# A change to a kernel

A Trainium2 kernel in raw Bass. Each change is traced through the code before it is run; then its result is given, and at the end why.

## The inputs

From the reference program:

~~~python
D_MODEL = 1024
BATCH = 1
SEQ = 1024
DEPTH = 1
N_META = 16
MIX_WIDTH = D_MODEL
ATTN_WIDTH = MIX_WIDTH // 2
POOL_WIDTH = MIX_WIDTH - ATTN_WIDTH
ATTN_HEAD_DIM = 64
ATTN_HEADS = ATTN_WIDTH // (2 * ATTN_HEAD_DIM)
ATTN_VALUE_DIM = 2 * ATTN_HEAD_DIM
POOL_WINDOWS = (2, 4, 8, 16)
POOL_GROUPS = len(POOL_WINDOWS)
POOL_GROUP_DIM = POOL_WIDTH // POOL_GROUPS
IN_WIDTH = 3 * ATTN_WIDTH + POOL_WIDTH
N_EXPERTS = 16
EXPERT_CAPACITY_FACTOR = 2
D_FF = 2048
ROPE_THETA = 10000.0
Q_BLOCK = 128
EPS = 1e-6
kernel_name = "hymba_diffattn_pool_ecmoe_block"
_drawn_inputs = setup_inputs
def setup_inputs(seed: int = 0) -> dict:
    key = jax.random.key(seed)
    ks = jax.random.split(key, 20)
    f32 = jnp.float32
    nrm = lambda k, shape, s: jax.random.normal(k, shape, f32) * s
    gain = lambda k, shape: 1.0 + 0.01 * jax.random.normal(k, shape, f32)
    return {
        "x": nrm(ks[0], (BATCH, SEQ, D_MODEL), 1.0),
        "meta_tokens": nrm(ks[1], (N_META, D_MODEL), 1.0),
        "ln1_g": gain(ks[2], (DEPTH, D_MODEL)),
        "w_in": nrm(ks[3], (DEPTH, D_MODEL, IN_WIDTH), D_MODEL ** -0.5),
        "q_norm_g": gain(ks[4], (DEPTH, ATTN_HEAD_DIM)),
        "k_norm_g": gain(ks[5], (DEPTH, ATTN_HEAD_DIM)),
        "lambda_q1": nrm(ks[6], (DEPTH, ATTN_HEAD_DIM), 0.1),
        "lambda_k1": nrm(ks[7], (DEPTH, ATTN_HEAD_DIM), 0.1),
        "lambda_q2": nrm(ks[8], (DEPTH, ATTN_HEAD_DIM), 0.1),
        "lambda_k2": nrm(ks[9], (DEPTH, ATTN_HEAD_DIM), 0.1),
        "subln_g": gain(ks[10], (DEPTH, ATTN_VALUE_DIM)),
        "pool_w": nrm(ks[11], (DEPTH, POOL_GROUPS, POOL_GROUP_DIM, POOL_GROUP_DIM), POOL_GROUP_DIM ** -0.5),
        "pool_scale": gain(ks[12], (DEPTH, POOL_WIDTH)),
        "w_out": nrm(ks[13], (DEPTH, MIX_WIDTH, D_MODEL), MIX_WIDTH ** -0.5),
        "ln2_g": gain(ks[14], (DEPTH, D_MODEL)),
        "w_router": nrm(ks[15], (DEPTH, D_MODEL, N_EXPERTS), D_MODEL ** -0.5),
        "w_gate": nrm(ks[16], (DEPTH, N_EXPERTS, D_MODEL, D_FF), D_MODEL ** -0.5),
        "w_up": nrm(ks[17], (DEPTH, N_EXPERTS, D_MODEL, D_FF), D_MODEL ** -0.5),
        "w_down": nrm(ks[18], (DEPTH, N_EXPERTS, D_FF, D_MODEL), D_FF ** -0.5),
    }
def setup_inputs(seed=0):
    import zlib
    import numpy as np
    out = dict(_drawn_inputs(seed))
    spreads = {}
    factors = {'ln1_g': 4.781,
     'q_norm_g': 8.0,
     'k_norm_g': 7.616,
     'lambda_q1': 11.607,
     'lambda_k2': 22.328,
     'subln_g': 64.0,
     'pool_scale': 21.987,
     'ln2_g': 18.195}
    for name, (base, spread) in spreads.items():
        noise = np.random.default_rng([zlib.crc32(name.encode()), seed]).standard_normal(out[name].shape)
        drawn = base * np.exp(spread * noise) if base else spread * noise
        out[name] = __import__('jax').numpy.asarray(drawn.astype(out[name].dtype))
    for name, factor in factors.items():
        out[name] = (out[name] * factor).astype(out[name].dtype)
    return out
~~~

## The kernel

This version passes the check below. Parts that the changes do not touch are left out, as marked.

~~~python
from contextlib import ExitStack
import numpy as np
# ... lines 3 to 8 stand in the diff
ALU = mybir.AluOpType
AX = mybir.AxisListType
P = 128
D = 1024
SEQ = 1024
META = 16
L = SEQ + META
KD = D // P
NT = -(-L // P)
HEADS = 4
DH = 64
DV = 2 * DH
GROUPS = 4
WINDOWS = (2, 4, 8, 16)
E = 16
FF = 2048
CAP = 2 * L // E
CAPX = CAP - P
EPS = 1e-6
LAM_INIT = 0.2
SCALE = DH ** -0.5
ROWS = [min(P, L - P * t) for t in range(NT)]
OFF = (0, 348, 694)
WID = (348, 346, 346)
CHS, CHW = 346, 348
LS = 3 * CHW
KEY0 = [OFF[c] + P * j for c in range(3) for j in range(3)]
KEYS = [(P, P, WID[c] - 2 * P)[j] for c in range(3) for j in range(3)]
KPOS = [CHW * c + OFF[c] - CHS * c + P * j for c in range(3) for j in range(3)]
PADW = 8
# ... lines 39 to 45 stand in the diff
C_SIN = C_COS + L
C_END = C_SIN + L
def constants():
    c = np.zeros((P, C_END), np.float32)
    p = np.arange(P)
# ... lines 51 to 62 left out
    ang = t.astype(np.float32)[None, :] * freq[p % half][:, None]
    c[:, C_COS:C_COS + L] = np.cos(ang)
    c[:, C_SIN:C_SIN + L] = np.sin(ang) * np.where(p % DH < half, -1.0, 1.0)[:, None]
    return c
def block_kernel(nc, x, meta_tokens, ln1_g, w_in, q_norm_g, k_norm_g, lambda_q1, lambda_k1,
                 lambda_q2, lambda_k2, subln_g, pool_w, pool_scale, w_out, ln2_g, w_router,
                 w_gate, w_up, w_down, consts, out):
    sums = nc.dram_tensor("sums", [L, D], F32, kind="Internal").ap()
# ... lines 71 to 86 stand in the diff
            part = region[:, at:at + n]
            return part.rearrange("p (a b) -> p a b", **how) if how else part
        def xt(t):
            return ring[:, 4 * SLOT + t * D:4 * SLOT + (t + 1) * D] if t < NT - 1 else v_r[:, 0:D]
        hT = mix_r[:, :].rearrange("p (k t) -> p k t", k=KD)
        w_in_sb = [slot(s).rearrange("p (k n) -> p k n", k=KD) for s in range(4)]
        qT = cut(qk_r, 0, HEADS * L, a=HEADS)
# ... lines 94 to 107 left out
        hx = [cut(qk_r, i * D, D) for i in (0, 1)]
        h2 = [cut(qk_r, (2 + i) * D, D) for i in (0, 1)]
        hn = [cut(qk_r, (4 + i) * D, D) for i in (0, 1)]
        hnT = [cut(qk_r, (6 + i) * D, D, a=KD) for i in (0, 1)]
        g2 = trig_r[:, 0:D]
        affT = trig_r[0:E, D:D + L]
        lgT = tmp_r[0:E, 0:NT * P]
# ... lines 115 to 127 stand in the diff
        swap = cst[:, C_SWAP:C_SWAP + P]
        dv_mean = cst[:, C_ONE:C_ONE + P]
        edge = cst[:, C_EDGE:C_COS].rearrange("p (g c) -> p g c", g=GROUPS)
        poolw = sb("poolw", [P, GROUPS, P])
        wr = sb("wr", [P, KD, E])
        g1 = sb("g1", [P, KD])
        gq = sb("gq", [P, 2])
# ... lines 135 to 151 left out
        gcur = sb("gcur", [P, 2])
        PS = ctx.enter_context(nc.psum_tensor("PS", [P, 8, 512], F32))
        def two_banks(b, rows=P):
            return PS[0:rows, b:b + 2, :].rearrange("p b n -> p (b n)")
# ... lines 156 to 158 left out
        s_wout = sem("s_wout")
        eps_set, pad_set = sem("eps_set"), sem("pad_set")
        ssq, var_ready, std_ready, xs_ready, xtr, hT_ready = (
            sem(n) for n in ("ssq", "var_ready", "std_ready", "xs_ready", "xtr", "hT_ready"))
        proj_done, proj_taken, ms_done, sw_done, rt_ready, qk_ready, sq_ready = (
            sem(n) for n in ("proj_done", "proj_taken", "ms_done", "sw_done", "rt_ready", "qk_ready",
                             "sq_ready"))
        dve_chain, pool_chain, pads_set, win_ready, pool_d = (
            sem(n) for n in ("dve_chain", "pool_chain", "pads_set", "win_ready", "pool_d"))
        lam_dot, lam_exp, lam_ready = sem("lam_dot"), sem("lam_exp"), sem("lam_ready")
        scores, nb_ready, exp_done, diff_ready, tr_done, tr_taken, b7_done, b7_taken = (
            sem(n) for n in ("scores", "nb_ready", "exp_done", "diff_ready", "tr_done", "tr_taken",
                             "b7_done", "b7_taken"))
        osq, oms, ort, o_ready = sem("osq"), sem("oms"), sem("ort"), sem("o_ready")
        s_hx = [sem("s_hx0"), sem("s_hx1")]
        wo_done, h2_ready, ssq2, var2, std2, hn_ready, hn_tr, hnT_ready, rout_done, lgT_ready = (
            sem(n) for n in ("wo_done", "h2_ready", "ssq2", "var2", "std2", "hn_ready", "hn_tr",
                             "hnT_ready", "rout_done", "lgT_ready"))
        s_sums, s_table = [sem("s_sums0"), sem("s_sums1")], [sem("s_table0"), sem("s_table1")]
# ... lines 178 to 189 stand in the diff
        pool_left = [(g, c) for g in range(GROUPS) for c in range(3)]
        for s in range(1, STEPS + 1):
            if (s - 1) % 3 == 2:
                b7.append((s, "pv", (s - 1) // 3))
            elif pool_left:
                b7.append((s, "pool", pool_left.pop(0)))
        assert not pool_left
# ... lines 197 to 200 left out
        def _(sp):
            sp.dma_start(cst[:], consts[:, 0:C_COS]).then_inc(s_cst, 16)
            for t in range(NT):
                if t == 0:
                    sp.dma_start(xt(0)[0:META, :], meta_tokens).then_inc(s_x[0], 16)
                    sp.dma_start(xt(0)[META:P, :], x[0, 0:P - META, :]).then_inc(s_x[0], 16)
# ... lines 207 to 209 left out
            with nc.allow_non_contiguous_dma(reason="small parameters"):
                sp.dma_start(g1[:], ln1_g.rearrange("o (k p) -> p (o k)", p=P)).then_inc(s_par, 16)
                for m in range(2):
                    at = slice(DH * m, DH * m + DH)
                    sp.dma_start(gq[at, 0:1], q_norm_g.rearrange("o p -> p o")).then_inc(s_par, 16)
                    sp.dma_start(gq[at, 1:2], k_norm_g.rearrange("o p -> p o")).then_inc(s_par, 16)
                sp.dma_start(sg[:, 0:1], subln_g.rearrange("o p -> p o")).then_inc(s_par, 16)
                sp.dma_start(psc[:], pool_scale.rearrange("o (g p) -> p (o g)", p=P)).then_inc(s_par, 16)
            for j in range(4):
                sp.dma_start(w_in_sb[j], w_in[0].rearrange("(k p) n -> p k n", p=P)[:, :, 512 * j:512 * j + 512]
                             ).then_inc(s_win[j], 16)
                if j == 0:
                    sp.dma_start(trig_r[:], consts[:, C_COS:C_END]).then_inc(s_trig, 16)
                if j == 1:
                    with nc.allow_non_contiguous_dma(reason="small parameters"):
                        for n, v in enumerate((lambda_q1, lambda_k1, lambda_q2, lambda_k2)):
                            sp.dma_start(lamv[:, n, :], v[0, :].partition_broadcast(P)).then_inc(s_lam, 16)
                        sp.dma_start(poolw[:], pool_w[0].rearrange("g c d -> c g d")).then_inc(s_par, 16)
                        sp.dma_start(wr[:], w_router[0].rearrange("(k p) e -> p k e", p=P)).then_inc(s_par, 16)
            sp.wait_ge(proj_done, 24)
            for half in range(2):
                sp.dma_start(w_out_sb[half], w_out[0].rearrange("(k p) n -> p k n", p=P)[:, :, 512 * half:512 * half + 512]
# ... lines 232 to 263 stand in the diff
                    sp.wait_ge(h2_ready, t - 1)
                if t == 0:
                    sp.dma_start(hx[0][0:META, :], meta_tokens).then_inc(s_hx[0], 16)
                    sp.dma_start(hx[0][META:P, :], x[0, 0:P - META, :]).then_inc(s_hx[0], 16)
                else:
                    a = P * t - META
                    sp.dma_start(hx[b][0:ROWS[t], :], x[0, a:a + ROWS[t], :]).then_inc(s_hx[b], 16)
            load_hx(0)
            load_hx(1)
            for t in range(NT):
                R = ROWS[t]
                if t + 2 < NT:
                    load_hx(t + 2)
                sp.wait_ge(h2_ready, t + 1)
                sp.dma_start(sums[P * t:P * t + R, :], h2[t % 2][0:R, :]).then_inc(s_sums[t % 2], 16)
# ... lines 279 to 287 stand in the diff
            sp.wait_ge(s_scatx, 16 * E)
            sp.dma_start(out[0], sums[META:L, :]).then_inc(s_out, 16)
            sp.wait_ge(s_out, 16)
        @block.gpsimd
        def _(pool):
# ... lines 293 to 299 left out
            for g in range(GROUPS):
                pool.memset(pbuf[:, g, 0:PADW], 0.0).then_inc(pads_set, 1)
                pool.memset(pbuf[:, g, PADW + L:LP], 0.0).then_inc(pads_set, 1)
            pool.wait_ge(pads_set, 2 * GROUPS)
            n = 0
            for g in range(GROUPS):
                pool.wait_ge(proj_taken, 33 + 3 * (g + 1))
                src = pbuf[:, g, :]
                for lv in range(g + 1):
                    reach = 2 ** g - 2 ** lv if lv else 2 ** g - 1
                    lo, hi = PADW - reach, PADW + L + reach
                    a, b = (1, 0) if lv == 0 else (2 ** (lv - 1), 2 ** (lv - 1))
                    if lv == 0 and g:
                        pool.wait_ge(pool_d, g)
                    dst = lev[n % 2]
# ... lines 315 to 317 left out
                    src = dst
                    n += 1
                ins.then_inc(win_ready, 1)
            def gather(e):
                pool.tensor_copy(gidx[:, 0:1], idx[:, 0, bass.ds(e, 1)]).then_inc(gidx_set, 1)
                pool.tensor_copy(gidx[0:CAPX, 1:2], idx[0:CAPX, 1, bass.ds(e, 1)]).then_inc(gidx_set, 1)
                pool.wait_ge(gidx_set, 2)
                pool.indirect_dma_start(xg, None, table, bass.IndirectOffsetOnAxis(ap=gidx[:, 0:1], axis=0)
                                        ).then_inc(s_gath, 16)
                pool.indirect_dma_start(xgx, None, table, bass.IndirectOffsetOnAxis(ap=gidx[0:CAPX, 1:2], axis=0)
                                        ).then_inc(s_gathx, 16)
                pool.sem_clear(gidx_set)
            def scatter(e, first):
# ... lines 331 to 337 stand in the diff
                pool.indirect_dma_start(sums, bass.IndirectOffsetOnAxis(ap=sidx[:, 0:1], axis=0), y_sb, None,
                                        compute_op=ALU.add).then_inc(s_scat, 16)
                pool.indirect_dma_start(sums, bass.IndirectOffsetOnAxis(ap=sidx[0:CAPX, 1:2], axis=0), yx_sb, None,
                                        compute_op=ALU.add).then_inc(s_scatx, 16)
                pool.sem_clear(sidx_set)
# ... lines 343 to 359 stand in the diff
        @block.scalar
        def _(act):
            act.wait_ge(eps_set, 1)
            def root1(t):
# ... lines 364 to 374 left out
            def rope_root(i):
# ... lines 376 to 378 left out
                W = WID[i % 3]
# ... lines 380 to 408 left out
            def exps(s, m):
# ... lines 410 to 414 left out
                act.activation(p.rearrange("p (c t) -> p c t", c=3), PS[0:R, 3 * m:3 * m + 3, 0:CHW], ACT.Exp, bias=nb[0:R, s % 2, m:m + 1],
                               scale=SCALE, accum_out=zs[0:R, s % 2, 0, m:m + 1]).then_inc(exp_done, 1)
# ... lines 417 to 424 left out
            def take_b7(s):
                if s not in b7_of:
                    return
                n, kind, what = b7_of[s]
# ... lines 429 to 433 left out
                else:
                    g, c = what
                    act.activation(mixT[:, HEADS + g, OFF[c]:OFF[c] + WID[c]], PS[:, 7, 0:WID[c]], ACT.Identity,
                                   scale=psc[:, g:g + 1]).then_inc(b7_taken, 1)
# ... lines 438 to 445 left out
            def o_root(j):
# ... lines 447 to 449 left out
                W = WID[j % 3]
# ... lines 451 to 460 left out
            def take_hn(t):
# ... lines 462 to 465 left out
                act.activation(hnT[t % 2][:, :, 0:R], two_banks(4).rearrange("p (k r) -> p k r", k=KD)[:, :, 0:R],
                               ACT.Copy).then_inc(hnT_ready, 1)
                act.wait_ge(rout_done, t + 1)
                act.activation(lgT[:, P * t:P * t + R], PS[0:E, 6, 0:R], ACT.Copy).then_inc(lgT_ready, 1)
# ... lines 470 to 476 left out
                act.wait_ge(var2, t + 1)
                act.activation(st2[0:R, 2, t:t + 1], st2[0:R, 1, t:t + 1], ACT.Sqrt).then_inc(std2, 1)
                if t:
                    take_hn(t - 1)
# ... lines 481 to 510 stand in the diff
            def link(ins):
                steps[0] += 1
                ins.then_inc(dve_chain, 1)
                dve.wait_ge(dve_chain, steps[0])
            def scale_rows(t):
# ... lines 516 to 518 left out
                dve.tensor_scalar(xt(t)[0:R, :], xt(t)[0:R, :], st[0:R, 3, t:t + 1], None, ALU.mult).then_inc(xs_ready, 1)
            def take_xt(t):
                R = ROWS[t]
                dve.wait_ge(xtr, t + 1)
                for b in range(2):
                    gain = g1[:, 4 * b:4 * b + 4].unsqueeze(2).broadcast_to([P, 4, R])
                    dve.tensor_tensor(hT[:, 4 * b:4 * b + 4, P * t:P * t + R],
                                      PS[:, 2 * (t % 2) + b, :].rearrange("p (k r) -> p k r", k=4)[:, :, 0:R],
                                      gain, ALU.mult).then_inc(hT_ready, 1)
# ... lines 528 to 547 left out
            for i in range(24):
                n, c = i // 3, i % 3
                W = WID[c]
                at = slice(OFF[c], OFF[c] + W)
                dst = (qT, kT)[n % 2][:, n // 2, at]
# ... lines 553 to 598 left out
            for j in range(12):
                h, c = j // 3, j % 3
                W = WID[c]
                part = mixT[:, h, OFF[c]:OFF[c] + W]
# ... lines 603 to 608 left out
            for t in range(NT):
# ... lines 610 to 620 left out
                dve.scalar_tensor_tensor(out=hn[b][0:R, :], in0=h2[b][0:R, :], scalar=st2[0:R, 3, t:t + 1],
                                         in1=g2[0:R, :], op0=ALU.mult, op1=ALU.mult).then_inc(hn_ready, 1)
# ... lines 623 to 625 left out
            dve.tensor_tensor(lg, lp, sm[:, 0, :].unsqueeze(2).broadcast_to([P, NT, E]), ALU.subtract).then_inc(lg_sub, 1)
# ... lines 627 to 629 left out
            dve.tensor_tensor(lg, lg, sm[:, 2, :].unsqueeze(2).broadcast_to([P, NT, E]), ALU.mult).then_inc(aff_ready, 1)
# ... lines 631 to 637 left out
                    link(dve.match_replace(affT, best, affT, -1.0))
            dve.tensor_copy(mif, mi).then_inc(ids_ready, 1)
            dve.wait_ge(ids_tr, 1)
# ... lines 641 to 700 stand in the diff
            for t in range(NT):
                R = ROWS[t]
                pe.wait_ge(xs_ready, t + 1)
                if t >= 2:
                    pe.wait_ge(hT_ready, 2 * (t - 1))
                for k in range(KD):
# ... lines 707 to 709 left out
            def stats(i):
                W = WID[i % 3]
# ... lines 712 to 753 left out
            def score(s, m):
# ... lines 755 to 758 left out
                at = slice(DH * m, DH * m + DH)
# ... lines 760 to 763 left out
            def transposes(s):
                R = ROWS[s % NT]
                pe.wait_ge(diff_ready, s + 1)
                for b in range(3):
                    if s or b:
                        pe.wait_ge(tr_taken, 3 * s + b)
                    for kt in range(3 * b, 3 * b + 3):
                        at = 2 * LS * (s % 2) + KPOS[kt]
# ... lines 772 to 774 left out
            def use_b7(s):
                if s not in b7_of:
                    return
                n, kind, what = b7_of[s]
# ... lines 779 to 803 left out
            for j in range(12):
                W = WID[j % 3]
# ... lines 806 to 826 left out
            for t in range(NT):
# ... lines 828 to 834 left out
                ins.then_inc(wo_done, 1)
# ... lines 836 to 845 left out
            for t in range(NT):
                ins = pe.transpose(PS[0:E, t // 4, (t % 4) * P:(t % 4) * P + P], lg[:, t, :], ident)
            ins.then_inc(aff_tr, 1)
            pe.wait_ge(ids_ready, 1)
# ... lines 850 to 933 stand in the diff
    import numpy as _np
    import concourse.bacc as _bacc
    from concourse import mybir as _mybir
# ... lines 937 to 946 left out
~~~

## The check

Each version is built for the chip and then run in the instruction-level simulator with its race detector on. The run must end, and the outputs must be finite and agree with the reference within bounds. A version can fail by a data race, a semaphore race, a deadlock, NaN or inf, wrong values, a read of memory that it has not written, or a refusal by the build. The simulator fills memory that was never written with NaN and refuses most reads of bytes that still belong to an earlier tile. The race detector takes semaphore waits and drains, with what follows from them, as order. Queue order serves between TensorE's matmuls and transposes, except in the row-tile case below; on another engine it does not order a compute instruction's write after an earlier compute instruction's read, whatever the distance. It also counts as data races, when nothing orders them, two engines on one PSUM bank and 32-partition quadrant, reads included; two matmuls from different row tiles of one tiling mode into one bank and quadrant; and two Pool instructions in which different Q7 cores both read or both write the same 16 partitions, the cores being counted from each operand's start partition. A wait on an engine's compute instruction covers its earlier compute instructions. Most reads of SBUF or PSUM bytes last written under another tensor's name are refused, padding included.

## Change 1, to the kernel above

~~~diff
--- before.py
+++ after.py
@@ -3,6 +3,8 @@
 import concourse.bass as bass
 from concourse import mybir
 F32 = mybir.dt.float32
+F32R = mybir.dt.float32r
+BF16 = mybir.dt.bfloat16
 U32 = mybir.dt.uint32
 I32 = mybir.dt.int32
 ACT = mybir.ActivationFunctionType
@@ -39,7 +41,12 @@
 LP = L + 2 * PADW
 ROUNDS = -(-CAP // 8)
 SLOT = 8 * 512
-JB = FF // 512
+FT = FF // P
+RAW, CUT = 4, 3
+CG, CD = FF // 256, D // 256
+CH = CG + CD
+TILES = 2 * CH
+SMALL = 204160
 C_ID, C_BLK, C_SWAP, C_ONE = 0, P, 2 * P, 3 * P
 C_EDGE = 4 * P
 C_COS = C_EDGE + GROUPS * 16
@@ -71,16 +78,17 @@
     table = nc.dram_tensor("table", [L, D], F32, kind="Internal").ap()
     ctx = ExitStack()
     with ctx:
-        def sb(name, shape, dt=F32):
-            return ctx.enter_context(nc.sbuf_tensor(name, shape, dt))
         def sem(name):
             return ctx.enter_context(nc.semaphore(name))
-        ring = sb("ring", [P, 6 * SLOT])
-        mix_r = sb("mix_r", [P, KD * L])
-        qk_r = sb("qk_r", [P, 2 * HEADS * L])
-        v_r = sb("v_r", [P, NT * HEADS * DV])
-        trig_r = sb("trig_r", [P, 2 * L])
-        tmp_r = sb("tmp_r", [P, 9 * CHW])
+        base = -(-nc.sbuf_base // 64) * 64
+        def at(name, offset, shape, dt=F32):
+            return nc.alloc_sbuf_tensor_at(name, [P] + shape, dt, offset=base + offset)
+        ring = at("ring", 0, [6 * SLOT])
+        mix_r = at("mix_r", 98304, [KD * L])
+        qk_r = at("qk_r", 131584, [2 * HEADS * L])
+        v_r = at("v_r", 164864, [NT * HEADS * DV])
+        trig_r = at("trig_r", 183296, [2 * L])
+        tmp_r = at("tmp_r", 191616, [9 * CHW])
         def slot(s):
             return ring[:, s * SLOT:(s + 1) * SLOT]
         def cut(region, at, n, **how):
@@ -115,13 +123,32 @@
         lg = cut(tmp_r, NT * P, NT * E, a=NT)
         mv, mif, mi = (tmp_r[0:E, at:at + 8 * ROUNDS] for at in (1500, 1700, 1900))
         mi = mi.bitcast(U32)
-        xT = cut(mix_r, 0, KD * CAP, a=KD)
-        yT = cut(mix_r, KD * CAP, KD * CAP, a=KD)
-        aff = cut(mix_r, 2 * KD * CAP, 8 * CAP)
-        act_T = aff.rearrange("p (b f c) -> p b f c", b=2, f=4)
-        silu = [cut(mix_r, 3 * KD * CAP + i * CAP, CAP) for i in (0, 1)]
-        xg, xgx = v_r[:, 0:D], v_r[0:CAPX, D:2 * D]
-        y_sb, yx_sb = v_r[:, 2 * D:3 * D], v_r[0:CAPX, 3 * D:4 * D]
+        raw = [at(f"raw{i}", i * 4 * SLOT, [SLOT]) for i in range(RAW)]
+        w_hi = [at(f"w_hi{i}", (RAW + i) * 4 * SLOT, [SLOT], F32R) for i in range(CUT)]
+        w_lo = [at(f"w_lo{i}", (RAW + CUT) * 4 * SLOT + i * 2 * SLOT, [SLOT], BF16) for i in range(CUT)]
+        place = [(RAW + CUT) * 4 * SLOT + CUT * 2 * SLOT]
+        def next_at(name, shape, dt=F32):
+            here = place[0]
+            place[0] += -(-int(np.prod(shape)) * (2 if dt == BF16 else 4) // 32) * 32
+            return at(name, here, shape, dt)
+        x_hl = next_at("x_hl", [KD, 2 * CAP], F32R)
+        x_bf = next_at("x_bf", [KD, CAP], BF16)
+        a_hl = next_at("a_hl", [FT, 2 * CAP], F32R)
+        a_bf = next_at("a_bf", [FT, CAP], BF16)
+        low_sum = [next_at(f"low_sum{i}", [2, CAP]) for i in (0, 1)]
+        gu = [next_at(f"gu{i}", [2, 2, CAP]) for i in (0, 1)]
+        silu = [next_at(f"silu{i}", [2, CAP]) for i in (0, 1)]
+        act_f = [next_at(f"act_f{i}", [2, CAP]) for i in (0, 1)]
+        ypart = [next_at(f"ypart{i}", [CAP]) for i in (0, 1)]
+        yT = next_at("yT", [KD, CAP])
+        xg_r, xgx_r, y_r, yx_r = (next_at(n, [D]) for n in ("xg", "xgx", "y", "yx"))
+        xg, xgx, y_sb, yx_sb = xg_r[:, :], xgx_r[0:CAPX, :], y_r[:, :], yx_r[0:CAPX, :]
+        assert place[0] <= SMALL
+        nc_rest = [SMALL]
+        def sb(name, shape, dt=F32):
+            here = nc_rest[0]
+            nc_rest[0] += -(-int(np.prod(shape[1:])) * 4 // 32) * 32
+            return nc.alloc_sbuf_tensor_at(name, shape, dt, offset=base + here)
         cst = sb("cst", [P, C_COS])
         ident = cst[:, C_ID:C_ID + P]
         blk_mean = cst[:, C_BLK:C_BLK + P]
@@ -178,12 +205,14 @@
         lg_tr, lg_sub, lg_exp, aff_ready, aff_tr, ids_ready, ids_tr, route_ready = (
             sem(n) for n in ("lg_tr", "lg_sub", "lg_exp", "aff_ready", "aff_tr", "ids_ready",
                              "ids_tr", "route_ready"))
-        s_w = [sem(f"s_w{i}") for i in range(6)]
-        gidx_set, s_gath, s_gathx, xg_tr, xT_ready = (
-            sem(n) for n in ("gidx_set", "s_gath", "s_gathx", "xg_tr", "xT_ready"))
-        gu_done, silu_ready, act_ready, down_done, yT_ready, y_tr, y_taken, gcur_set = (
-            sem(n) for n in ("gu_done", "silu_ready", "act_ready", "down_done", "yT_ready", "y_tr",
-                             "y_taken", "gcur_set"))
+        s_w = [[sem(f"s_w{i}{h}") for h in (0, 1)] for i in range(RAW)]
+        gidx_set, s_gath, s_gathx, xg_tr, xh_ready, xl_ready = (
+            sem(n) for n in ("gidx_set", "s_gath", "s_gathx", "xg_tr", "xh_ready", "xl_ready"))
+        hi_ready, lo_ready, tile_done, part_ready, gu_ready, silu_ready, ahi_ready = (
+            sem(n) for n in ("hi_ready", "lo_ready", "tile_done", "part_ready", "gu_ready", "silu_ready",
+                             "ahi_ready"))
+        a_pool, a_mul, a_dve, ypart_ready, y_ready, y_tr, y_taken, gcur_set = (
+            sem(n) for n in ("a_pool", "a_mul", "a_dve", "ypart_ready", "y_ready", "y_tr", "y_taken", "gcur_set"))
         sidx_set, s_scat, s_scatx, s_out = (sem(n) for n in ("sidx_set", "s_scat", "s_scatx", "s_out"))
         STEPS = HEADS * NT
         b7 = []
@@ -232,32 +261,24 @@
                              ).then_inc(s_wout, 16)
             sp.wait_ge(qk_ready, 24)
             sp.dma_start(g2, ln2_g[0, :].partition_broadcast(P)).then_inc(s_g2, 16)
-            def load(e, j, kind):
-                one = bass.ds(e, 1)
-                s = 3 * (j % 2) + kind
-                if kind < 2:
-                    w = (w_gate, w_up)[kind][0].rearrange("e (k p) f -> e p k f", p=P)[one, :, :, 512 * j:512 * j + 512]
-                    dst = slot(s).rearrange("p (k n) -> p k n", k=KD)
-                    src = w.rearrange("e p k f -> p (e k) f")
-                else:
-                    w = w_down[0][one, 512 * j:512 * j + 512, :].rearrange("e (k p) n -> e p k n", p=P)
-                    dst = slot(s).rearrange("p (k n) -> p k n", k=4)
-                    src = w.rearrange("e p k n -> p (e k) n")
-                sp.dma_start(dst, src).then_inc(s_w[s], 16)
-            def load_expert(e, js=range(JB)):
-                for j in js:
-                    sp.wait_ge(gu_done, 16 * e + 4 * j - 4)
-                    load(e, j, 0)
-                    load(e, j, 1)
-                    sp.wait_ge(down_done, 4 * e + j - 1)
-                    load(e, j, 2)
-            sp.wait_ge(b7_taken, [n for n, (_, k, _) in enumerate(b7) if k == "pool"][-1] + 1)
-            sp.wait_ge(pool_d, GROUPS)
-            load(0, 1, 1)
-            load(0, 1, 2)
+            def load(e, c):
+                one, s = bass.ds(e, 1), c % RAW
+                for h in range(2):
+                    if c < CG:
+                        w = (w_gate, w_up)[h][0].rearrange("e (k p) f -> e p k f", p=P)
+                        src = w[one, :, :, 256 * c:256 * c + 256]
+                    else:
+                        w = w_down[0].rearrange("e (k p) n -> e p k n", p=P)
+                        src = w[one, :, 8 * h:8 * h + 8, 256 * (c - CG):256 * (c - CG) + 256]
+                    sp.dma_start(raw[s][:, 2048 * h:2048 * h + 2048].rearrange("p (k n) -> p k n", k=8),
+                                 src.rearrange("e p k n -> p (e k) n")).then_inc(s_w[s][h], 16)
+            def load_expert(e, cs=range(CH)):
+                for c in cs:
+                    sp.wait_ge(lo_ready, TILES * e + 2 * (c - RAW) + 2)
+                    load(e, c)
             sp.wait_ge(b7_done, len(b7))
-            load(0, 0, 2)
-            load(0, 1, 0)
+            load(0, 2)
+            load(0, 3)
             def load_hx(t):
                 b = t % 2
                 if t >= 2:
@@ -279,9 +300,9 @@
                 sp.wait_ge(hn_ready, t + 1)
                 sp.dma_start(table[P * t:P * t + R, :], hn[t % 2][0:R, :]).then_inc(s_table[t % 2], 16)
             sp.wait_ge(wo_done, NT)
-            load(0, 0, 0)
-            load(0, 0, 1)
-            load_expert(0, (2, 3))
+            load(0, 0)
+            load(0, 1)
+            load_expert(0, range(RAW, CH))
             with sp.Fori(1, E) as e:
                 load_expert(e)
             sp.wait_ge(s_scat, 16 * E)
@@ -331,7 +352,7 @@
                 if not first:
                     pool.wait_ge(s_scat, 16 * e)
                     pool.wait_ge(s_scatx, 16 * e)
-                pool.wait_ge(y_taken, 3 * e + 3)
+                pool.wait_ge(y_taken, 2 * e + 2)
                 pool.tensor_copy(sidx[:, 0:1], idx[:, 0, bass.ds(e, 1)]).then_inc(sidx_set, 1)
                 pool.tensor_copy(sidx[0:CAPX, 1:2], idx[0:CAPX, 1, bass.ds(e, 1)]).then_inc(sidx_set, 1)
                 pool.wait_ge(sidx_set, 2)
@@ -343,17 +364,34 @@
             for s in (*s_table, *s_sums):
                 pool.wait_ge(s, 16 * (NT // 2 + (s in (s_table[0], s_sums[0]))))
             pool.wait_ge(route_ready, 4)
+            def hidden(e, c, first=False):
+                if c == 1 and not first:
+                    pool.wait_ge(a_dve, e)
+                pool.wait_ge(silu_ready, CG * e + c + 1)
+                up = gu[c % 2][:, :, 1, :]
+                pool.tensor_tensor(act_f[c % 2][:], silu[c % 2][:], up, ALU.mult).then_inc(a_pool, 1)
+                pool.tensor_tensor(a_bf[:, 2 * c:2 * c + 2, :], silu[c % 2][:], up, ALU.mult).then_inc(a_pool, 1)
+                pool.wait_ge(ahi_ready, CG * e + c + 1)
+                pool.tensor_tensor(a_hl[:, 2 * c:2 * c + 2, CAP:2 * CAP], act_f[c % 2][:],
+                                   a_hl[:, 2 * c:2 * c + 2, 0:CAP].bitcast(F32), ALU.subtract).then_inc(a_pool, 1)
+            def expert(e, n=2, last=False):
+                if not last:
+                    if n:
+                        pool.wait_ge(xg_tr, 3 * e + 3)
+                    else:
+                        pool.wait_ge(xg_tr, 3)
+                    gather(e + 1)
+                for c in range(CG - 2):
+                    hidden(e, c, first=n == 0)
+                if n:
+                    scatter(e - 1, n == 1)
+                hidden(e, CG - 2)
             gather(0)
-            pool.wait_ge(xg_tr, 1)
-            gather(1)
-            pool.wait_ge(xg_tr, 2)
-            gather(2)
-            scatter(0, True)
+            expert(0, 0)
+            expert(1, 1)
             with pool.Fori(2, E - 1) as e:
-                pool.wait_ge(xg_tr, e + 1)
-                gather(e + 1)
-                scatter(e - 1, False)
-            scatter(E - 2, False)
+                expert(e)
+            expert(E - 1, last=True)
             scatter(E - 1, False)
             pool.wait_ge(s_scat, 16 * E)
             pool.wait_ge(s_scatx, 16 * E)
@@ -481,30 +519,86 @@
             take_hn(NT - 1)
             act.wait_ge(lg_sub, 1)
             act.activation(lg, lg, ACT.Exp).then_inc(lg_exp, 1)
-            def silus(e, j):
-                for f in range(4):
-                    n = 16 * e + 4 * j + f
-                    act.wait_ge(gu_done, n + 1)
-                    act.activation(silu[f % 2], PS[:, f % 2, 0:CAP], ACT.Silu).then_inc(silu_ready, 1)
-            def take_y(e):
-                act.wait_ge(y_tr, 3 * e + 1)
+            def cut_hi(e, c, h, first=False):
+                if not first:
+                    act.wait_ge(tile_done, TILES * e + 2 * (c - CUT) + 2)
+                act.wait_ge(s_w[c % RAW][h], 16 * (CH // RAW * e + c // RAW + 1))
+                act.activation(w_hi[c % CUT][:, 2048 * h:2048 * h + 2048], raw[c % RAW][:, 2048 * h:2048 * h + 2048],
+                               ACT.Copy).then_inc(hi_ready, 1)
+            def take_part(e, n):
+                act.wait_ge(tile_done, TILES * e + n + 1)
+                act.activation(low_sum[n % 2][:], PS[:, 2 * (n % 2):2 * (n % 2) + 2, CAP:2 * CAP], ACT.Copy
+                               ).then_inc(part_ready, 1)
+            def silus(e, c, first=False):
+                if c == 0 and not first:
+                    act.wait_ge(a_pool, 3 * (CG - 1) * e)
+                elif c == 1 and not first:
+                    act.wait_ge(a_dve, e)
+                elif c >= 2:
+                    act.wait_ge(a_pool, 3 * (CG - 1) * e + 3 * (c - 2) + 3)
+                act.wait_ge(gu_ready, 2 * CG * e + 2 * c + 2)
+                act.activation(silu[c % 2][:], gu[c % 2][:, :, 0, :], ACT.Silu).then_inc(silu_ready, 1)
+            def hidden_hi(e, c):
+                if c < CG - 1:
+                    act.wait_ge(a_pool, 3 * (CG - 1) * e + 3 * c + 1)
+                else:
+                    act.wait_ge(a_mul, e + 1)
+                act.activation(a_hl[:, 2 * c:2 * c + 2, 0:CAP], act_f[c % 2][:], ACT.Copy).then_inc(ahi_ready, 1)
+            def take_ypart(e, t):
+                act.wait_ge(tile_done, TILES * e + 2 * CG + t + 1)
+                act.activation(ypart[t % 2][:], PS[:, 4 + t % 2, CAP:2 * CAP], ACT.Copy).then_inc(ypart_ready, 1)
+            def take_x(e, b):
+                n = min(3, KD - 3 * b)
+                act.wait_ge(xg_tr, 3 * e + b + 1)
+                act.activation(x_hl[:, 3 * b:3 * b + n, 0:CAP],
+                               PS[:, 6 + b % 2, 0:n * CAP].rearrange("p (k c) -> p k c", k=n), ACT.Copy
+                               ).then_inc(xh_ready, 1)
+            def take_y(e, rest, first=False):
+                act.wait_ge(y_tr, 2 * e + rest + 1)
                 act.wait_ge(gcur_set, 2 * e + 2)
-                act.activation(y_sb, two_banks(5), ACT.Identity, scale=gcur[:, 0:1]).then_inc(y_taken, 1)
-                for b in range(2):
-                    act.wait_ge(y_tr, 3 * e + 2 + b)
-                    act.activation(yx_sb[:, 512 * b:512 * b + 512], PS[0:CAPX, 7, :], ACT.Identity,
-                                   scale=gcur[0:CAPX, 1:2]).then_inc(y_taken, 1)
-            def expert(e, first=False):
-                silus(e, 0)
-                silus(e, 1)
-                if not first:
-                    take_y(e - 1)
-                silus(e, 2)
-                silus(e, 3)
-            expert(0, first=True)
-            with act.Fori(1, E) as e:
+                if not rest:
+                    if not first:
+                        act.wait_ge(s_scat, 16 * e)
+                        act.wait_ge(s_scatx, 16 * e)
+                    act.activation(y_sb, two_banks(6), ACT.Identity, scale=gcur[:, 0:1]).then_inc(y_taken, 1)
+                else:
+                    act.activation(yx_sb, two_banks(6, CAPX), ACT.Identity, scale=gcur[0:CAPX, 1:2]).then_inc(y_taken, 1)
+            def expert(e, n=2, last=False):
+                for c in range(CH):
+                    ahead = not (last and c + 2 >= CH)
+                    early = n == 0 and c + 2 < CUT
+                    if 1 <= c <= CG:
+                        silus(e, c - 1, first=n == 0)
+                    if c == CG:
+                        hidden_hi(e, CG - 1)
+                    if ahead:
+                        cut_hi(e, c + 2, 0, first=early)
+                    take_part(e, 2 * c) if c < CG else take_ypart(e, 2 * (c - CG))
+                    if 1 <= c < CG:
+                        hidden_hi(e, c - 1)
+                    if ahead:
+                        cut_hi(e, c + 2, 1, first=early)
+                    take_part(e, 2 * c + 1) if c < CG else take_ypart(e, 2 * (c - CG) + 1)
+                    if n and c in (2, 4):
+                        take_y(e - 1, c == 4, first=n == 1)
+                    if not last and c == CG + 1:
+                        take_x(e + 1, 0)
+                        take_x(e + 1, 1)
+                    if not last and c == CG + 2:
+                        take_x(e + 1, 2)
+            act.wait_ge(wo_done, NT)
+            for c in range(2):
+                for h in range(2):
+                    cut_hi(0, c, h, first=True)
+            for b in range(3):
+                take_x(0, b)
+            expert(0, 0)
+            expert(1, 1)
+            with act.Fori(2, E - 1) as e:
                 expert(e)
-            take_y(E - 1)
+            expert(E - 1, last=True)
+            take_y(E - 1, 0)
+            take_y(E - 1, 1)
         @block.vector
         def _(dve):
             steps = [0]
@@ -641,60 +735,79 @@
             for n, (dst, rows) in enumerate(((idx[:, 0, :], P), (gat[:, 0, :], P), (idx[0:CAPX, 1, :], CAPX),
                                              (gat[0:CAPX, 1, :], CAPX))):
                 dve.tensor_copy(dst, PS[0:rows, 4, n * E:(n + 1) * E]).then_inc(route_ready, 1)
-            def take_x(e, first):
-                dve.wait_ge(xg_tr, e + 1)
+            def cut_lo(e, c, h):
+                cols = slice(2048 * h, 2048 * h + 2048)
+                dve.wait_ge(hi_ready, TILES * e + 2 * c + h + 1)
+                dve.tensor_tensor(w_lo[c % CUT][:, cols], raw[c % RAW][:, cols], w_hi[c % CUT][:, cols].bitcast(F32),
+                                  ALU.subtract).then_inc(lo_ready, 1)
+            def sum_gu(e, n, first=False):
+                c = n // 2
+                if n == 0 and not first:
+                    dve.wait_ge(a_pool, 3 * (CG - 1) * e)
+                elif n == 2 and not first:
+                    dve.wait_ge(a_dve, e)
+                elif n % 2 == 0 and n >= 4:
+                    dve.wait_ge(a_pool, 3 * (CG - 1) * e + 3 * (c - 2) + 3)
+                dve.wait_ge(part_ready, 2 * CG * e + n + 1)
+                dve.tensor_tensor(gu[c % 2][:, n % 2, :, :], PS[:, 2 * (n % 2):2 * (n % 2) + 2, 0:CAP], low_sum[n % 2][:],
+                                  ALU.add).then_inc(gu_ready, 1)
+            def last_hidden(e):
+                c = CG - 1
+                dve.wait_ge(a_pool, 3 * (CG - 1) * e + 3 * (c - 2) + 3)
+                dve.wait_ge(silu_ready, CG * e + c + 1)
+                up = gu[c % 2][:, :, 1, :]
+                dve.tensor_tensor(act_f[c % 2][:], silu[c % 2][:], up, ALU.mult).then_inc(a_mul, 1)
+                dve.tensor_tensor(a_bf[:, 2 * c:2 * c + 2, :], silu[c % 2][:], up, ALU.mult)
+                dve.wait_ge(ahi_ready, CG * e + c + 1)
+                dve.tensor_tensor(a_hl[:, 2 * c:2 * c + 2, CAP:2 * CAP], act_f[c % 2][:],
+                                  a_hl[:, 2 * c:2 * c + 2, 0:CAP].bitcast(F32), ALU.subtract).then_inc(a_dve, 1)
+            def sum_y(e, t, first=False):
+                if t == 0 and not first:
+                    dve.wait_ge(y_tr, 2 * e)
+                dve.wait_ge(ypart_ready, KD * e + t + 1)
+                dve.tensor_tensor(yT[:, t, :], PS[:, 4 + t % 2, 0:CAP], ypart[t % 2][:], ALU.add).then_inc(y_ready, 1)
+            def take_x(e, b):
+                n = min(3, KD - 3 * b)
+                ks = slice(3 * b, 3 * b + n)
+                src = PS[:, 6 + b % 2, 0:n * CAP].rearrange("p (k c) -> p k c", k=n)
+                dve.wait_ge(xh_ready, 3 * e + b + 1)
+                dve.tensor_tensor(x_hl[:, ks, CAP:2 * CAP], src, x_hl[:, ks, 0:CAP].bitcast(F32), ALU.subtract
+                                  ).then_inc(xl_ready, 1)
+                dve.tensor_copy(x_bf[:, ks, :], src).then_inc(xl_ready, 1)
+            def set_gates(e, first=False):
                 if not first:
-                    dve.wait_ge(gu_done, 16 * e)
-                for b in range(3):
-                    n = min(3, KD - 3 * b)
-                    dve.tensor_copy(xT[:, 3 * b:3 * b + n, :],
-                                    PS[:, 5 + b, 0:n * CAP].rearrange("p (k c) -> p k c", k=n)).then_inc(xT_ready, 1)
-            def acts(e, j, wait_down=True):
-                if wait_down:
-                    dve.wait_ge(down_done, 4 * e + j - 1)
-                for f in range(4):
-                    dve.wait_ge(silu_ready, 16 * e + 4 * j + f + 1)
-                    dve.tensor_tensor(act_T[:, j % 2, f, :], silu[f % 2], PS[:, f % 2, CAP:2 * CAP], ALU.mult
-                                      ).then_inc(act_ready, 1)
-            def take_yT(e, first):
-                dve.wait_ge(down_done, 4 * e + 4)
-                if not first:
-                    dve.wait_ge(y_tr, 3 * e)
-                for b in range(3):
-                    n = min(3, KD - 3 * b)
-                    dve.tensor_copy(yT[:, 3 * b:3 * b + n, :],
-                                    PS[:, 2 + b, 0:n * CAP].rearrange("p (k c) -> p k c", k=n)).then_inc(yT_ready, 1)
-                if not first:
-                    dve.wait_ge(s_scat, 16 * e)
-                    dve.wait_ge(s_scatx, 16 * e)
+                    dve.wait_ge(y_taken, 2 * e)
                 dve.tensor_copy(gcur[:, 0:1], gat[:, 0, bass.ds(e, 1)]).then_inc(gcur_set, 1)
                 dve.tensor_copy(gcur[0:CAPX, 1:2], gat[0:CAPX, 1, bass.ds(e, 1)]).then_inc(gcur_set, 1)
-            dve.wait_ge(route_ready, 4)
-            take_x(0, True)
-            acts(0, 0, False)
-            acts(0, 1, False)
-            acts(0, 2)
-            acts(0, 3)
-            take_x(1, False)
-            acts(1, 0)
-            take_yT(0, True)
-            acts(1, 1)
-            acts(1, 2)
-            acts(1, 3)
-            take_x(2, False)
+            def expert(e, n=2, last=False):
+                for c in range(CH):
+                    ahead = not (last and c + 2 >= CH)
+                    if c == CG:
+                        last_hidden(e)
+                    if ahead:
+                        cut_lo(e, c + 2, 0)
+                    sum_gu(e, 2 * c, n == 0) if c < CG else sum_y(e, 2 * (c - CG), n == 0)
+                    if ahead:
+                        cut_lo(e, c + 2, 1)
+                    sum_gu(e, 2 * c + 1, n == 0) if c < CG else sum_y(e, 2 * (c - CG) + 1, n == 0)
+                    if n and c == 0:
+                        set_gates(e - 1, n == 1)
+                    if not last and c == CG + 1:
+                        take_x(e + 1, 0)
+                        take_x(e + 1, 1)
+                    if not last and c == CG + 2:
+                        take_x(e + 1, 2)
+            for c in range(2):
+                for h in range(2):
+                    cut_lo(0, c, h)
+            for b in range(3):
+                take_x(0, b)
+            expert(0, 0)
+            expert(1, 1)
             with dve.Fori(2, E - 1) as e:
-                acts(e, 0)
-                take_yT(e - 1, False)
-                acts(e, 1)
-                acts(e, 2)
-                acts(e, 3)
-                take_x(e + 1, False)
-            acts(E - 1, 0)
-            take_yT(E - 2, False)
-            acts(E - 1, 1)
-            acts(E - 1, 2)
-            acts(E - 1, 3)
-            take_yT(E - 1, False)
+                expert(e)
+            expert(E - 1, last=True)
+            set_gates(E - 1)
         @block.tensor
         def _(pe):
             pe.wait_ge(s_cst, 16)
@@ -850,84 +963,91 @@
             for n, (src, at, rows) in enumerate(((mif, 0, P), (mv, 0, P), (mif, P, CAPX), (mv, P, CAPX))):
                 ins = pe.transpose(PS[0:rows, 4, n * E:(n + 1) * E], src[:, at:at + rows], ident[0:E, 0:E])
             ins.then_inc(ids_tr, 1)
-            def x_transposes(e, first):
-                pe.wait_ge(s_gath, 16 * e + 16)
-                pe.wait_ge(s_gathx, 16 * e + 16)
-                if not first:
-                    pe.wait_ge(y_taken, 3 * e - 3)
-                for k in range(KD):
-                    at = (k % 3) * CAP
-                    pe.transpose(PS[:, 5 + k // 3, at:at + P], xg[:, k * P:(k + 1) * P], ident)
-                    ins = pe.transpose(PS[:, 5 + k // 3, at + P:at + CAP], xgx[:, k * P:(k + 1) * P],
+            def x_transposes(e, b, first=False):
+                if b == 0:
+                    pe.wait_ge(s_gath, 16 * e + 16)
+                    pe.wait_ge(s_gathx, 16 * e + 16)
+                    if not first:
+                        pe.wait_ge(y_taken, 2 * e - 2)
+                if b == 2:
+                    pe.wait_ge(xl_ready, 6 * e + 2)
+                for k in range(3 * b, min(3 * b + 3, KD)):
+                    to = (k % 3) * CAP
+                    pe.transpose(PS[:, 6 + b % 2, to:to + P], xg[:, k * P:(k + 1) * P], ident)
+                    ins = pe.transpose(PS[:, 6 + b % 2, to + P:to + CAP], xgx[:, k * P:(k + 1) * P],
                                        ident[0:CAPX, 0:CAPX])
                 ins.then_inc(xg_tr, 1)
-            def gate_up(e, j, lag=True):
-                base = 3 * (j % 2)
-                if j == 0:
-                    pe.wait_ge(xT_ready, 3 * e + 3)
-                pe.wait_ge(s_w[base], 16 * (2 * e + j // 2 + 1))
-                pe.wait_ge(s_w[base + 1], 16 * (2 * e + j // 2 + 1))
-                for f in range(4):
-                    if lag or f >= 2:
-                        pe.wait_ge(act_ready, 16 * e + 4 * j + f - 1)
-                    for n in range(2):
-                        w = slot(base + n).rearrange("p (k n) -> p k n", k=KD)
-                        for k in range(KD):
-                            ins = pe.matmul(PS[:, f % 2, n * CAP:(n + 1) * CAP], w[:, k, f * P:(f + 1) * P],
-                                            xT[:, k, :], start=k == 0, stop=k == KD - 1)
-                    ins.then_inc(gu_done, 1)
-            def down(e, j, first=False):
-                base = 3 * (j % 2)
-                if j == 0 and not first:
-                    pe.wait_ge(yT_ready, 3 * e)
-                pe.wait_ge(s_w[base + 2], 16 * (2 * e + j // 2 + 1))
-                pe.wait_ge(act_ready, 16 * e + 4 * j + 4)
-                w = slot(base + 2).rearrange("p (k n) -> p k n", k=4)
+            def gate_up(e, n, early=False):
+                c, f = n // 2, n % 2
+                if n == 0:
+                    pe.wait_ge(xl_ready, 6 * e + 6)
+                if f == 0:
+                    pe.wait_ge(lo_ready, TILES * e + 2 * c + 2)
+                if not early:
+                    pe.wait_ge(gu_ready, 2 * CG * e + n - 1)
+                for h in range(2):
+                    bank = 2 * f + h
+                    hi, lo = (w[c % CUT][:, 2048 * h:2048 * h + 2048].rearrange("p (k n) -> p k n", k=KD)
+                              for w in (w_hi, w_lo))
+                    for k in range(KD):
+                        pe.matmul(PS[:, bank, 0:2 * CAP], hi[:, k, f * P:(f + 1) * P], x_hl[:, k, :],
+                                  start=k == 0, stop=False, skip_group_check=True)
+                    for k in range(KD):
+                        ins = pe.matmul(PS[:, bank, 0:CAP], lo[:, k, f * P:(f + 1) * P], x_bf[:, k, :],
+                                        start=False, stop=k == KD - 1, skip_group_check=True)
+                ins.then_inc(tile_done, 1)
+            def down(e, t, early=False):
+                c, f0 = CG + t // 2, (t % 2) * P
+                if t % 2 == 0:
+                    pe.wait_ge(lo_ready, TILES * e + 2 * c + 2)
+                if not early:
+                    pe.wait_ge(y_ready, KD * e + t - 1)
+                hi, lo = (w[c % CUT][:, :].rearrange("p (k n) -> p k n", k=FT) for w in (w_hi, w_lo))
+                if t == 0:
+                    pe.wait_ge(a_pool, 3 * (CG - 1) * e + 3 * (CG - 1))
+                late = FT - 2
+                for ks in (range(late), range(late, FT)):
+                    if t == 0 and ks[0]:
+                        pe.wait_ge(a_dve, e + 1)
+                    for k in ks:
+                        pe.matmul(PS[:, 4 + t % 2, 0:2 * CAP], hi[:, k, f0:f0 + P], a_hl[:, k, :],
+                                  start=k == 0, stop=False, skip_group_check=True)
+                    for k in ks:
+                        ins = pe.matmul(PS[:, 4 + t % 2, 0:CAP], lo[:, k, f0:f0 + P], a_bf[:, k, :],
+                                        start=False, stop=k == FT - 1, skip_group_check=True)
+                ins.then_inc(tile_done, 1)
+            def y_transposes(e, rest, last=False):
+                if rest:
+                    pe.wait_ge(y_taken, 2 * e + 1)
+                else:
+                    pe.wait_ge(y_ready, KD * e + KD)
+                    if not last:
+                        pe.wait_ge(xl_ready, 6 * e + 12)
                 for d in range(KD):
-                    for f in range(4):
-                        ins = pe.matmul(PS[:, 2 + d // 3, (d % 3) * CAP:(d % 3 + 1) * CAP], w[:, f, d * P:(d + 1) * P],
-                                        act_T[:, j % 2, f, :], start=j == 0 and f == 0 and d % 3 == 0,
-                                        stop=j == JB - 1 and f == 3, skip_group_check=True)
-                ins.then_inc(down_done, 1)
-            def y_transposes(e, last=False):
-                pe.wait_ge(yT_ready, 3 * e + 3)
-                if not last:
-                    pe.wait_ge(xT_ready, 3 * e + 6)
-                for d in range(KD):
-                    ins = pe.transpose(PS[:, 5 + d // 4, (d % 4) * P:(d % 4) * P + P], yT[:, d, 0:P], ident)
+                    src = yT[:, d, P:CAP] if rest else yT[:, d, 0:P]
+                    ins = pe.transpose(PS[0:CAPX if rest else P, 6 + d // 4, (d % 4) * P:(d % 4) * P + P], src, ident)
                 ins.then_inc(y_tr, 1)
-                for b in range(2):
-                    if b:
-                        pe.wait_ge(y_taken, 3 * e + 2)
-                    for d in range(4 * b, 4 * b + 4):
-                        ins = pe.transpose(PS[0:CAPX, 7, (d % 4) * P:(d % 4) * P + P], yT[:, d, P:CAP], ident)
-                    ins.then_inc(y_tr, 1)
-            x_transposes(0, True)
-            gate_up(0, 0, lag=False)
-            gate_up(0, 1)
-            down(0, 0, first=True)
-            gate_up(0, 2)
-            down(0, 1)
-            x_transposes(1, True)
-            gate_up(0, 3)
-            down(0, 2)
-            def expert(e, last=False):
-                gate_up(e, 0)
-                down(e - 1, 3)
-                gate_up(e, 1)
-                y_transposes(e - 1)
-                down(e, 0)
-                gate_up(e, 2)
-                down(e, 1)
-                if not last:
-                    x_transposes(e + 1, False)
-                gate_up(e, 3)
-                down(e, 2)
+            def expert(e, first=False, last=False):
+                for n in range(2 * CG):
+                    gate_up(e, n, early=first and n < 2)
+                    if not first and n in (3, 7):
+                        y_transposes(e - 1, n == 7)
+                for t in range(KD):
+                    down(e, t, early=first and t < 2)
+                    if not last and t == 1:
+                        x_transposes(e + 1, 0, first)
+                        x_transposes(e + 1, 1)
+                    if not last and t == 3:
+                        x_transposes(e + 1, 2)
+            pe.wait_ge(route_ready, 4)
+            for b in range(3):
+                x_transposes(0, b, True)
+            expert(0, first=True)
             with pe.Fori(1, E - 1) as e:
                 expert(e)
             expert(E - 1, last=True)
-            down(E - 1, 3)
-            y_transposes(E - 1, last=True)
+            y_transposes(E - 1, 0, last=True)
+            y_transposes(E - 1, 1)
 _INS = ["x", "meta_tokens", "ln1_g", "w_in", "q_norm_g", "k_norm_g", "lambda_q1", "lambda_k1", "lambda_q2",
         "lambda_k2", "subln_g", "pool_w", "pool_scale", "w_out", "ln2_g", "w_router", "w_gate", "w_up", "w_down"]
 def kernel(**inputs):
~~~

### Trace

1. Hunks in order.
- Constants: F32R, BF16, FT=16, RAW=4, CUT=3, CG=8, CD=4, CH=12, TILES=24, SMALL=204160; `JB` goes.
- SBUF: large regions placed by `at(...)`, with `raw`, `w_hi`, `w_lo`, `x_hl`, `a_hl` and others laid over them; `sb` starts at SMALL.
- Semaphores: `s_w` becomes 4x2; new `hi_ready`, `lo_ready`, `tile_done`, `a_pool`, `a_dve` and others.
- SP: twelve 256-column chunks per expert, two DMAs each.
- Pool: `hidden` is added, and gather/scatter are reordered.
- ACT: rounds weights, copies partial sums, runs Silu, evacuates x and y.
- DVE: residuals, sums, the last hidden chunk, gates.
- PE: F32R plus bf16 matmuls, banks 0-3 gate/up, 4-5 down, 6-7 transposes.

2. Space. CAP=130. raw 0–65536; w_hi to 114688; w_lo to 139264; x_hl (8320) to 147584; x_bf to 149664; a_hl (16640) to 166304; a_bf to 170464; low_sum 2x1056 to 172576; gu 2x2080 to 176736; silu to 178848; act_f to 180960; ypart to 182048; yT to 186208; four rows of D to 202592, below 204160. tmp_r ends at 191616+12528=204144. The region total matches the old sequence, so the small tensors grow by nothing but rounding.

3. Does an overlay destroy live data? raw[2], raw[3] are slots 2, 3, loaded after `b7_done`; raw[0], raw[1] are w_out's slots, loaded after `wo_done`. These are the old release points. w_hi[0..1] cover slots 4-5 and w_lo[0..1] (114688–131072) lie in mix_r; ACT writes after `act.wait_ge(wo_done, NT)` and DVE after `hi_ready`. w_lo[2] reaches into hx, but DVE writes it after `take_x(0, b)`, which depends on the gather, which depends on `s_table`, `s_sums` and `route_ready`. x_hl and a_hl over h2, hn, hnT have the same chain, as has xg over g2/affT/tmp_r. Closed. Readers in the left-out pool lines feed PE work that precedes `wo_done`.

4. Does each new name get its bytes before a read? raw by full-half DMAs; w_hi and w_lo by halves of 2048; x_hl columns 0:130 by ACT and 130:260 by DVE for all 8 k; a_hl rows 2c, 2c+1 for c=0..7; xgx and yx only rows 0:2, read only there. `bitcast(F32)` keeps the name. The function `at` is shadowed only by locals, parameters and a generator variable in the printed lines. Closed.

5. Operand legality. F32R matmul operands are both F32R, produced by writes into F32R tensors; the residual matmuls are both bf16. Output is 260 fp32, inside one 512-word bank. Pool's `hidden` touches only silu, gu, act_f, a_hl, a_bf, all SBUF. DVE adds take one PSUM input each. The Trainium skill's PSUM page says a first matmul clears the bank's written bits: each bank has one `start=k == 0` over columns 0:260, and the bf16 matmuls then add on 0:130. Closed.

6. Weight ring. Load c waits `TILES * e + 2 * (c - RAW) + 2`: c=4, e=0 needs 2 (chunk 0's residuals); c=0, e=1 needs 18 (chunk 8). DVE waited for `hi_ready`, so ACT's read is covered. `s_w` value 16*(3e+c//4+1): c=12 gives 16*(3e+4), the next expert's chunk 0. One DMA per semaphore is in flight. cut_hi(c) waits for tiles of chunk c-3: e=0, c=3 needs 2; c=12 needs 20. PE had waited `lo_ready`, so DVE's read of w_hi is covered too. Only c=0..2 of expert 0 skip it.

7. Banks 0-3. Tile n uses banks 2(n%2), +1. ACT reads them on `tile_done`, DVE on `part_ready`, PE returns on `gu_ready >= 16e+n-1`: n=2 needs 1, and n=0 at e=1 needs 15, tile 14. ACT and DVE never share a bank in time, and low_sum's rewrite follows from PE's wait. Banks 4-5: `y_ready` 8e+t-1 does the same, and ypart likewise.

8. Banks 6-7. x block 2 reuses bank 6 after `xl_ready >= 6e+2`, both DVE reads. y_transposes(e,0) waits 6e+12, all x(e+1) blocks; rest waits `y_taken` 2e+1; x_transposes(e+1,0) waits 2e. Is the last y_transposes(15,0) ordered after take_y(14,1)? It waits only `y_ready` 128, but sum_y waits ypart_ready, issued by ACT at c=8..11, after take_y at c=4; the wait covers earlier ACT work. Closed.

9. Same-engine hazards on act_f. Pool hidden(c) rewrites act_f[c%2] after its own read in hidden(c-2). It waits `silu_ready`, and ACT's silus(c) waited `a_pool >= 21e+3(c-2)+3`. c=0 uses 21e; c=1 uses `a_dve` e, since chunk 7 is DVE's. Pool's third instruction reads act_f after `ahi_ready`, which ACT gave after `a_pool` 21e+3c+1. last_hidden waits 18 into the expert, and its read of gu follows `silu_ready` 8e+8, behind gu_ready. Its a_bf write has no increment, but `a_dve` covers it.

10. gu and a_hl. sum_gu n=4 waits a_pool 3 (hidden 0); n=0 of the next expert waits 21e; n=2 waits `a_dve`. ACT rewriting a_hl in expert e follows tiles of e, behind down(e-1) on PE. x_hl for e+1 is written after xg_tr, behind all gate_up(e). down(0) waits a_pool 21(e+1) for k 0..13 and `a_dve` for 14, 15.

11. Deadlock, middle expert. Pool does hidden 0..5, then scatter(e-1), needing y_taken 2e. PE transposes y after tiles 3 and 7; ACT takes them at c=2 (after tile 5) and c=4 (after tile 9). PE's second transpose needs only the c=2 take. DVE set gates at c=0. hidden 6 then serves ACT c=7. ACT c=8 runs silus(7); DVE last_hidden follows; ACT hidden_hi(7) gets a_mul. Does ACT's cut_hi block that? c=8 waits chunk 7 only after hidden_hi(7). Closed.

12. Ends. x blocks 0, 1 come after t=1, taken at c=9 after t=3; block 2 comes after t=3, taken at c=10. y_sb rewrite for e waits s_scat 16e, scatter(e-1), already issued in expert e. gather(e+1) waits xg_tr 3e+3. gcur rewrite waits y_taken 2e. The removed DVE `route_ready` wait is replaced by the chain PE, ACT, xh_ready before set_gates.

13. Values. k=2c+f matches 256c+128f+p for w_down rows; h=0 is gate. hi·(x_hi+x_lo)+lo·x_bf drops only tiny terms, after routing is settled.

14. No fault found. The riskiest access is Pool's rewrite of act_f after its own read, closed by the silus wait on `a_pool`. What remains is builder behaviour: F32R outputs, and registers for many wait expressions. The forecast is a pass.

Verdict before the run: it passes the check (chance of passing: 79 in 100).

### Result

The version passed the check.

## Why change 1 passed

A near version was refused by the build:

~~~text
AssertionError: SBUF tensor part1_70 offset=188016 not aligned to 32
  line 1064, in kernel: block_kernel(nc, *args, out)
  line 138, in block_kernel: part = [next_at(f"part{i}", [2, CAP]) for i in (0, 1)]
  line 133, in next_at: return at(name, here, shape, dt)
  line 85, in at: return nc.alloc_sbuf_tensor_at(name, [P] + shape, dt, offset=base + offset)
~~~

From that version to this one:

~~~diff
--- before.py
+++ after.py
@@ -130,5 +130,5 @@
         def next_at(name, shape, dt=F32):
             here = place[0]
-            place[0] += int(np.prod(shape)) * (2 if dt == BF16 else 4)
+            place[0] += -(-int(np.prod(shape)) * (2 if dt == BF16 else 4) // 32) * 32
             return at(name, here, shape, dt)
         x_hl = next_at("x_hl", [KD, 2 * CAP], F32R)
@@ -136,5 +136,5 @@
         a_hl = next_at("a_hl", [FT, 2 * CAP], F32R)
         a_bf = next_at("a_bf", [FT, CAP], BF16)
-        part = [next_at(f"part{i}", [2, CAP]) for i in (0, 1)]
+        low_sum = [next_at(f"low_sum{i}", [2, CAP]) for i in (0, 1)]
         gu = [next_at(f"gu{i}", [2, 2, CAP]) for i in (0, 1)]
         silu = [next_at(f"silu{i}", [2, CAP]) for i in (0, 1)]
@@ -528,5 +528,5 @@
             def take_part(e, n):
                 act.wait_ge(tile_done, TILES * e + n + 1)
-                act.activation(part[n % 2][:], PS[:, 2 * (n % 2):2 * (n % 2) + 2, CAP:2 * CAP], ACT.Copy
+                act.activation(low_sum[n % 2][:], PS[:, 2 * (n % 2):2 * (n % 2) + 2, CAP:2 * CAP], ACT.Copy
                                ).then_inc(part_ready, 1)
             def silus(e, c, first=False):
@@ -750,5 +750,5 @@
                     dve.wait_ge(a_pool, 3 * (CG - 1) * e + 3 * (c - 2) + 3)
                 dve.wait_ge(part_ready, 2 * CG * e + n + 1)
-                dve.tensor_tensor(gu[c % 2][:, n % 2, :, :], PS[:, 2 * (n % 2):2 * (n % 2) + 2, 0:CAP], part[n % 2][:],
+                dve.tensor_tensor(gu[c % 2][:, n % 2, :, :], PS[:, 2 * (n % 2):2 * (n % 2) + 2, 0:CAP], low_sum[n % 2][:],
                                   ALU.add).then_inc(gu_ready, 1)
             def last_hidden(e):
~~~

The place most easily broken at build time is the hand-placed layout. Every SBUF tensor now gets an explicit offset, and the message shows the builder refusing an SBUF offset that is not a multiple of 32: "offset=188016 not aligned to 32". The rule comes from that message.

`low_sum` holds [2, 130] fp32, which is 1040 bytes, and 1040 is 32 × 32 + 16. In the near version `next_at` advanced by the bare size, so the second of the pair, `part1`, began 16 bytes past a multiple of 32. The line `place[0] += -(-int(np.prod(shape)) * (2 if dt == BF16 else 4) // 32) * 32` advances by 1056 instead. `base` is rounded to 64 and the fixed offsets are multiples of 32, so every `next_at` address is aligned. The `sb` helper rounds in the same way. The rename from `part` to `low_sum` does not bear on the refusal, but it is not idle: the vector block's own `part = mixT[:, h, OFF[c]:OFF[c] + W]` would have hidden the outer `part` from `sum_gu`.

At run time the riskiest reuse is `act_f`, `gu` and `silu`, two buffers each, shared by Pool, ACT and DVE. `silus` waits on `a_pool` at 21e+3(c-2)+3 for c from 2, on 21e for c=0 and on `a_dve` at e for c=1. Pool's `hidden` follows `silu_ready`, so its rewrite of `act_f` comes after the earlier reads.

On a chip. No chip run of this version is shown, and a pass in the simulator leaves that open.

The trace in hindsight. The forecast was right. Steps 2, 7, 9 and 11 carry it: space, PSUM turns, buffer reuse and progress all close on printed sizes and waits. Step 2 used the rounded sizes (1056 for 1040) but did not name alignment as the risk, which the near version's message shows.

Step 6 holds in "One DMA per semaphore is in flight": load c waits for chunk c-4's residuals, which follow that chunk's DMA on the same semaphore. "Only c=0..2 of expert 0 skip it" is right too, since `first=True` covers chunks 0 and 1 and `early` covers chunk 2. No number there fails.

Step 2's "the small tensors grow by nothing but rounding" and step 3's remark on Pool readers rest on left-out lines. The pass settles the doubt about F32R outputs and registers.

To carry over. When a change replaces allocator calls with hand-computed SBUF offsets, check that each running offset is rounded to the builder's 32-byte alignment, especially after a tensor whose byte size is not a multiple of 32.
